# A change to a kernel

A Trainium2 kernel in raw Bass. Each change is traced through the code before it is run; then its result is given, and at the end why.

## The inputs

From the reference program:

~~~python
D_MODEL = 1024
BATCH = 1
SEQ = 512
DEPTH = 1
D_MIX = D_MODEL
DA_HEADS = 4
DA_HEAD_DIM = 64
DA_V_DIM = 2 * DA_HEAD_DIM
DA_WIDTH = DA_HEADS * DA_V_DIM
RW_HEAD = 64
RW_WIDTH = D_MIX - DA_WIDTH
RW_HEADS = RW_WIDTH // RW_HEAD
DECAY_LORA = 64
AAA_LORA = 64
GATE_LORA = 128
DA_COLS = 3 * DA_WIDTH
RW_COLS = 3 * RW_WIDTH + DECAY_LORA + AAA_LORA + GATE_LORA
IN_COLS = DA_COLS + RW_COLS
ROPE_THETA = 10000.0
Q_BLOCK = 128
N_EXPERTS = 32
TOP_K = 4
D_FF = D_MODEL
SWIGLU_ALPHA = 1.702
SWIGLU_LIMIT = 7.0
MOE_BLOCK = 128
NORM_EPS = 1e-5
GN_EPS = 64e-5
kernel_name = "hybrid_diffattn_rwkv7_moe"
F32 = jnp.float32
_drawn_inputs = setup_inputs
def setup_inputs(seed: int = 0) -> dict:
    key = jax.random.key(seed)
    ks = jax.random.split(key, 32)
    L = DEPTH
    nrm = lambda k, shape, scale: jax.random.normal(k, shape, F32) * scale
    uni = lambda k, shape, lo, hi: jax.random.uniform(k, shape, F32, lo, hi)
    return {
        'x': nrm(ks[0], (BATCH, SEQ, D_MODEL), 1.0),
        'positions': jnp.broadcast_to(jnp.arange(SEQ, dtype=jnp.int32), (BATCH, SEQ)),
        'attn_norm_w': 1.0 + nrm(ks[1], (L, D_MODEL), 0.02),
        'w_in': nrm(ks[2], (L, D_MODEL, IN_COLS), D_MODEL ** -0.5),
        'shift_mu': uni(ks[3], (L, RW_COLS), 0.0, 1.0),
        'lambda_q1': nrm(ks[4], (L, DA_HEAD_DIM), 0.1),
        'lambda_k1': nrm(ks[5], (L, DA_HEAD_DIM), 0.1),
        'lambda_q2': nrm(ks[6], (L, DA_HEAD_DIM), 0.1),
        'lambda_k2': nrm(ks[7], (L, DA_HEAD_DIM), 0.1),
        'subln_w': 1.0 + nrm(ks[8], (L, DA_V_DIM), 0.02),
        'rw_w0': uni(ks[9], (L, RW_WIDTH), -6.0, 0.0),
        'rw_w2': nrm(ks[10], (L, DECAY_LORA, RW_WIDTH), 0.1 * DECAY_LORA ** -0.5),
        'rw_a0': nrm(ks[11], (L, RW_WIDTH), 0.5),
        'rw_a2': nrm(ks[12], (L, AAA_LORA, RW_WIDTH), AAA_LORA ** -0.5),
        'rw_g2': nrm(ks[13], (L, GATE_LORA, RW_WIDTH), GATE_LORA ** -0.5),
        'rw_k_k': 0.85 + nrm(ks[14], (L, RW_WIDTH), 0.02),
        'rw_k_a': 1.0 + nrm(ks[15], (L, RW_WIDTH), 0.02),
        'rw_r_k': nrm(ks[16], (L, RW_HEADS, RW_HEAD), 0.1),
        'rw_lnx_w': 1.0 + nrm(ks[17], (L, RW_WIDTH), 0.02),
        'rw_lnx_b': nrm(ks[18], (L, RW_WIDTH), 0.01),
        'w_out': nrm(ks[19], (L, D_MIX, D_MODEL), D_MIX ** -0.5),
        'ffn_norm_w': 1.0 + nrm(ks[20], (L, D_MODEL), 0.02),
        'router_w': nrm(ks[21], (L, D_MODEL, N_EXPERTS), D_MODEL ** -0.5),
        'router_b': nrm(ks[22], (L, N_EXPERTS), 0.01),
        'mlp1_w': nrm(ks[23], (L, N_EXPERTS, D_MODEL, 2 * D_FF), D_MODEL ** -0.5),
        'mlp1_b': nrm(ks[24], (L, N_EXPERTS, 2 * D_FF), 0.01),
        'mlp2_w': nrm(ks[25], (L, N_EXPERTS, D_FF, D_MODEL), D_FF ** -0.5),
        'mlp2_b': nrm(ks[26], (L, N_EXPERTS, D_MODEL), 0.01),
        'final_norm_w': 1.0 + nrm(ks[27], (D_MODEL,), 0.02),
    }
def setup_inputs(seed=0):
    import zlib
    import numpy as np
    out = dict(_drawn_inputs(seed))
    spreads = {}
    factors = {'rw_w2': 4.49,
     'rw_k_k': 3.197,
     'rw_k_a': 3.497,
     'rw_lnx_w': 3.203,
     'rw_lnx_b': 4.143,
     'mlp1_b': 8.0,
     'mlp2_b': 8.0,
     'final_norm_w': 3.118}
    for name, (base, spread) in spreads.items():
        noise = np.random.default_rng([zlib.crc32(name.encode()), seed]).standard_normal(out[name].shape)
        drawn = base * np.exp(spread * noise) if base else spread * noise
        out[name] = __import__('jax').numpy.asarray(drawn.astype(out[name].dtype))
    for name, factor in factors.items():
        out[name] = (out[name] * factor).astype(out[name].dtype)
    return out
~~~

## The kernel

This version passes the check below. Parts that the changes do not touch are left out, as marked.

~~~python
from contextlib import ExitStack
import numpy as np
import concourse.bass as bass
from concourse import mybir
F32 = mybir.dt.float32
F32R = mybir.dt.float32r
I32 = mybir.dt.int32
U32 = mybir.dt.uint32
ALU = mybir.AluOpType
ACT = mybir.ActivationFunctionType
AX = mybir.AxisListType
P = 128
D = 1024
S = 512
NT = S // P
KT = D // P
IN_TILES = 26
HEADS = 4
# ... lines 19 to 26 left out
TURNS = EXPERTS + 1
# ... lines 28 to 30 left out
NATIVE = (6, 10)
FIRST_NATIVE = (6, 9)
# ... lines 33 to 36 left out
LAST_COL, RANK_COLS = 3, 5
# ... lines 38 to 41 left out
DOWN = 4
STREAM = EXPERTS * PIECES
OUT_ORDER = (0, 4, 1, 5, 2, 6, 3, 7)
READY = 6
# ... lines 46 to 48 left out
RING = 4
ALPHA = 1.702
SILU_MAX = float(ALPHA * 7.0 / (1.0 + np.exp(-ALPHA * 7.0)))
ROUNDS = S // HALF
LIST_ROWS = ROUNDS * P * EXPERTS
# ... lines 54 to 105 left out
        self.sem, self.names, self.next = sem, list(names), 0
# ... lines 107 to 116 left out
def build_program(nc, d, out):
    _, at = constant_tables()
    with ExitStack() as top:
        def sb(stack, name, shape, dt=F32):
            return stack.enter_context(nc.sbuf_tensor(name, shape, dt))
        def two_views(name, stack, shape):
# ... lines 123 to 125 left out
        def sem(name):
            return top.enter_context(nc.semaphore(name))
        psum = top.enter_context(nc.psum_tensor("psum", [P, 8, 512], F32))
        cst = sb(top, "cst", [P, d["cst"].shape[1]])
        cols = sb(top, "cols", [P, d["cols"].shape[1]])
        stat = sb(top, "stat", [P, 64])
        def con(name, a=0, b=None):
            lo, hi = at[name]
            return cst[:, lo + a:(lo + b if b is not None else hi)]
        ident = con("ident")
        def bank(n, a=0, b=512, rows=slice(0, P)):
            return psum[rows, n, a:b]
        h2_dram = nc.dram_tensor("h2_rows", (S, D), F32, kind="Internal").ap()
        sum_dram = nc.dram_tensor("sum_rows", (S, D), F32, kind="Internal").ap()
        list_dram = nc.dram_tensor("slot_lists", (LIST_ROWS, 2), F32, kind="Internal").ap()
        rank = sb(top, "rank", [P, NT, EXPERTS])
        rank_at = sb(top, "rank_of_place", [P, NT, RANK_COLS])
        expert_at = sb(top, "expert_of_place", [P, EXPERTS], I32)
        pick_at = sb(top, "pick_of_place", [P, TURNS])
        place_of_expert = sb(top, "place_of_expert", [P, EXPERTS])
        info = sb(top, "info", [P, NT, 2], F32R)
        flags = sb(top, "flags", [P, ROUNDS], I32)
# ... lines 148 to 158 stand in the diff
            down_b = sb(late, "down_bias", [P, D], F32R)
            turned = sb(late, "gates_turned", [P, S], F32R)
# ... lines 161 to 167 stand in the diff
            with ExitStack() as st:
                experts(nc, d, sb, sem, st, g, route, con, ident, psum, bank, out)
ORDER = ([24, 25, 16, 12, 20]
# ... lines 171 to 191 left out
              + [f"ex{lv}_0", f"ex{lv}_1"] + [[], [], ["er"], ["bon", "shade"], []][lv] + [f"max{lv - 1}"]]
           + ["rl3", "nl3", "a3", "eg", "eh", "e_q"] + [f"z{c}" for c in range(1, 8)]
           + ["o_out", "y_n", "ot1", "ot2"])
# ... lines 195 to 200 stand in the diff
    s_cst_rest = sem("rest_of_cst_loaded")
    s_cst, s_cols, s_lam, s_pos = sem("cst_loaded"), sem("cols_loaded"), sem("lam_loaded"), sem("pos_loaded")
# ... lines 203 to 205 left out
    s_xt, s_hh, s_hl = sem("x_turned"), sem("h_hi"), sem("h_lo")
# ... lines 207 to 216 left out
    pall = home[:, 0:6 * (S + 1)].rearrange("p (a s) -> p a s", a=6)
    cosb = home[:, 6 * (S + 1):6 * (S + 1) + S]
    sinb = home[:, 6 * (S + 1) + S:6 * (S + 1) + 2 * S]
# ... lines 220 to 224 left out
    shared, shared_r = g["two_views"]("inputs_then_w_out", st, [P, 8, S])
# ... lines 226 to 273 left out
    x_v = d["x"][0].rearrange("(t p) c -> p t c", p=P)
# ... lines 275 to 281 left out
    def flat(a):
        return a.rearrange("p a b -> p (a b)")
# ... lines 284 to 299 left out
    def par(j, n):
        return cols[:, first + j * NPAR + n:first + j * NPAR + n + 1]
    @block.sync
    def _(sp):
        for t in range(NT):
            if not t:
                sp.dma_start(cst[:, 0:P + 1], d["cst"][:, 0:P + 1]).then_inc(s_cst, 16)
            sp.dma_start(work[:, t, :], x_v[:, t, :]).then_inc(s_x[t], 16)
        for n in range(IN_TILES):
            if n == 2:
                sp.dma_start(cst[:, P + 1:], d["cst"][:, P + 1:]).then_inc(s_cst_rest, 16)
            if n >= 2:
                sp.wait_ge(s_wlo, n - 1)
            sp.dma_start(w_raw[:, n % 2], w_v[:, :, ORDER[n] * P:(ORDER[n] + 1) * P]).then_inc(s_w[n % 2], 16)
            if n == 2:
                sp.dma_start(lj[:, 0].rearrange("p j n -> p (j n)"), d["w2a2"]).then_inc(s_lora, 16)
                sp.dma_start(lj[:, 1].rearrange("p j n -> p (j n)"), d["g2"]).then_inc(s_lora, 16)
        for i, k in enumerate(OUT_ORDER):
            if i < 2:
                sp.wait_ge(s_wlo, IN_TILES + i - 1)
# ... lines 320 to 330 stand in the diff
        nc.gpsimd.dma_start(posi[:], d["positions"].to_broadcast([P, S])).then_inc(s_pos, 16)
        nc.gpsimd.dma_start(lam[:].rearrange("p a b -> p (a b)"), d["lam"].to_broadcast([P, 256])).then_inc(s_lam, 16)
        nc.gpsimd.dma_start(rwf[:], d["router_w"][0].rearrange("(p k) e -> p k e", p=P)).then_inc(s_router, 16)
        nc.gpsimd.dma_start(rb[:], d["router_b"].to_broadcast([P, EXPERTS])).then_inc(s_router, 16)
# ... lines 335 to 353 left out
        for dst, shift in ((ang, 0.25), (turns, 0.0)):
            chain(nc.gpsimd.tensor_scalar(cosb[:], sinb[:], float(1 / two_pi), shift, ALU.mult, ALU.add))
            chain(nc.gpsimd.tensor_scalar(cosb[:], cosb[:], 12582912.0, None, ALU.add))
            chain(nc.gpsimd.tensor_scalar(cosb[:], cosb[:], 12582912.0, None, ALU.subtract))
# ... lines 358 to 368 left out
        nc.gpsimd.dma_start(g["list_dram"].rearrange("(p r) w -> p r w", p=P), empty).then_inc(s_emptied, 16)
        pool.wait_ge(s_emptied, 16)
        for j in range(HEADS):
# ... lines 372 to 374 left out
                pool.wait_ge(AC.sem, AC.reached(j - 1, f"o_copy{NT - 1}"))
            for a in range(0, P, CH // 2):
# ... lines 377 to 382 stand in the diff
            act.wait_ge(s_w[n % 2], 16 * (n // 2 + 1))
            if n >= 3:
                act.wait_ge(s_prod, n - 2)
            nc.scalar.activation(w_hi[:, n % 3], w_raw[:, n % 2], ACT.Copy).then_inc(s_whi, 1)
# ... lines 387 to 394 left out
        def split_out(i):
            n = IN_TILES + i
            act.wait_ge(s_w[n % 2], 16 * (n // 2 + 1))
            if i < READY:
                act.wait_ge(s_prod, min(n - 2, IN_TILES))
            else:
                act.wait_ge(PE.sem, PE.reached(HEADS - 1, "t_v"))
                act.wait_ge(DV.sem, DV.reached(HEADS - 1, "bon"))
            nc.scalar.activation(w_out_part(i, False), w_out_raw(i), ACT.Copy).then_inc(s_whi, 1)
        def raise_o(i):
            if i < READY:
                act.wait_ge(DV.sem, DV.reached(HEADS - 2, "ot2"))
            else:
                act.wait_ge(DV.sem, DV.reached(HEADS - 1, "o_out" if i == READY else "ot2"))
            nc.scalar.activation(o_hi[i], o_t[:, OUT_ORDER[i], :], ACT.Copy).then_inc(s_oh, 1)
# ... lines 410 to 415 left out
        for t in range(NT):
            act.wait_ge(s_x[t], 16)
            nc.scalar.activation(squares[t], work[:, t, :], ACT.Square, accum_out=stat[:, t:t + 1]).then_inc(s_sq, 1)
            act.wait_ge(s_sq, t + 1)
            nc.scalar.activation(stat[:, 4 + t:5 + t], stat[:, t:t + 1], ACT.Sqrt, bias=stat[:, 63:64], scale=1.0 / D).then_inc(s_sd, 1)
# ... lines 421 to 424 left out
        for k in range(KT):
            act.wait_ge(s_xt, k + 1)
            nc.scalar.activation(h_hi[:, k, :], bank(k), ACT.Copy, scale=cols[:, k:k + 1]).then_inc(s_hh, 1)
# ... lines 428 to 447 left out
        nc.scalar.activation(stat[:, 18:20], stat[:, 16:18], ACT.Exp).then_inc(s_lex, 1)
        for j in range(HEADS):
            more = j < HEADS - 1
# ... lines 451 to 468 left out
            nc.scalar.activation(sg_w[:], bank(2), ACT.Sigmoid, bias=par(j, 3)).then_inc(AC.sem, AC.step("sig_w"))
# ... lines 470 to 472 left out
            nc.scalar.activation(aa[:], bank(3), ACT.Sigmoid, bias=par(j, 4)).then_inc(AC.sem, AC.step("sig_a"))
# ... lines 474 to 481 left out
            nc.scalar.activation(khat[:], aa[:], ACT.Identity, scale=par(j, 6), bias=less(j, 6)).then_inc(AC.sem, AC.step("keep"))
# ... lines 483 to 493 left out
            if more:
                split(n0 + 3)
            else:
                split_out(0)
                raise_o(0)
                raise_o(1)
                split_out(1)
# ... lines 501 to 518 stand in the diff
            nc.scalar.activation(kh[:].rearrange("p a b -> p (a b)"), bank(0), ACT.Copy).then_inc(AC.sem, AC.step("e_khat"))
# ... lines 520 to 529 stand in the diff
            output_copied(2)
# ... lines 531 to 538 stand in the diff
            exponents(3)
            for h in range(2):
                act.wait_ge(PE.sem, PE.reached(j, f"wu{h}"))
# ... lines 542 to 545 left out
            nc.scalar.activation(ast[:, 28:32], ast[:, 24:28], ACT.Ln, bias=con("eps"), scale=1.0 / P).then_inc(AC.sem, AC.step("o_log"))
# ... lines 547 to 552 left out
            if more:
                copy_out(n0 + 4)
                split(n0 + 7)
            else:
                split_out(6)
# ... lines 558 to 560 left out
            nc.scalar.activation(ysq[:].rearrange("p (c n) -> p c n", c=2), psum[:, 0:2, 0:256], ACT.Square).then_inc(AC.sem, AC.step("y_sq"))
            if more:
# ... lines 563 to 567 left out
            nc.scalar.activation(yr[:], bank(7), ACT.Ln, bias=con("gn_eps"), scale=1.0 / CH).then_inc(AC.sem, AC.step("y_log"))
            act.wait_ge(AC.sem, AC.reached(j, "y_log"))
            nc.scalar.activation(yr[:], yr[:], ACT.Exp, scale=-0.5).then_inc(AC.sem, AC.step("y_rs"))
        raise_o(7)
        for t in range(NT):
            if t >= 2:
                act.wait_ge(s_ss, t - 1)
            act.wait_ge(s_x2, t + 1)
            nc.scalar.activation(flat(w_raw[:, t % 2]), x[:, t, :], ACT.Square, accum_out=stat[:, 24 + t:25 + t]).then_inc(s_ss, 1)
        act.wait_ge(s_ss, NT)
        nc.scalar.activation(stat[:, 28:32], stat[:, 24:28], ACT.Sqrt, bias=con("eps"), scale=1.0 / D).then_inc(s_root, 1)
    @block.vector
    def _(dve):
        def split(n):
            dve.wait_ge(s_whi, n + 1)
            nc.vector.tensor_tensor(w_lo[:, n % 3], w_raw[:, n % 2], w_hi[:, n % 3].bitcast(F32), ALU.subtract).then_inc(s_wlo, 1)
        def split_out(i):
            dve.wait_ge(s_whi, IN_TILES + i + 1)
            nc.vector.tensor_tensor(w_out_part(i, True), w_out_raw(i), w_out_part(i, False).bitcast(F32), ALU.subtract).then_inc(s_wout_lo[i], 1)
        def lower_o(i):
            if not i:
                dve.wait_ge(s_emptied, 16)
            dve.wait_ge(s_oh, i + 1)
            nc.vector.tensor_tensor(o_lo(i), o_t[:, OUT_ORDER[i], :], o_hi[i].bitcast(F32), ALU.subtract).then_inc(s_ol, 1)
# ... lines 592 to 598 stand in the diff
        for t in range(NT):
            dve.wait_ge(s_sd, t + 1)
            nc.vector.reciprocal(stat[:, 8 + t:9 + t], stat[:, 4 + t:5 + t]).then_inc(s_rstd, 1)
            dve.wait_ge(s_rstd, t + 1)
            nc.vector.tensor_scalar(work[:, t, :], work[:, t, :], stat[:, 8 + t:9 + t], None, ALU.mult).then_inc(s_xn, 1)
        split(0)
        split(1)
        for k in range(KT):
            dve.wait_ge(s_hh, k + 1)
            nc.vector.scalar_tensor_tensor(h_lo[:, k, :], bank(k), cols[:, k:k + 1], h_hi[:, k, :].bitcast(F32),
                                           ALU.mult, ALU.subtract).then_inc(s_hl, 1)
        split(2)
        nc.vector.tensor_scalar(rest[:], cols[:, first:first + HEADS * NPAR], -1.0, 1.0, ALU.mult, ALU.add).then_inc(s_rest, 1)
        dve.wait_ge(s_cst_rest, 16)
        nc.vector.tensor_copy(masks[:, 0, :], ident)
        nc.vector.tensor_copy(masks[:, 1, :], con("causal")).then_inc(s_rest, 1)
        dve.wait_ge(s_lam, 16)
        for n in range(2):
            if n:
                dve.wait_ge(s_lam1, n)
            nc.vector.tensor_tensor_reduce(lamp[:], lam[:, 2 * n, :], lam[:, 2 * n + 1, :], 1.0, 0.0, ALU.mult, ALU.add,
                                           stat[:, 16 + n:17 + n]).then_inc(s_lam1, 1)
        dve.wait_ge(s_router, 48)
        nc.vector.tensor_tensor(rwf[:], rwf[:], scale[:].rearrange("p (k a) -> p k a", a=1).to_broadcast([P, KT, EXPERTS]), ALU.mult).then_inc(s_scaled, 1)
        for n, dst in ((0, sq), (1, aa)):
            split(3 + n)
            dve.wait_ge(s_out, n + 1)
            nc.vector.tensor_tensor(w3[:, n, :], tile_of(n, 0), tile_of(n), ALU.subtract).then_inc(s_set2, 1)
# ... lines 627 to 634 left out
        for j in range(HEADS):
            more = j < HEADS - 1
# ... lines 637 to 640 left out
            def largest(i):
                dve.wait_ge(PE.sem, PE.reached(j, f"score{i}"))
                nc.vector.tensor_reduce(ast[:, 2 * i:2 * i + 2], psum[:, 6:8, 0:(i + 1) * P], AX.X, ALU.max, negate=True).then_inc(
# ... lines 644 to 692 left out
            for h in range(2):
# ... lines 694 to 697 left out
                nc.vector.tensor_tensor(xx[:, h].rearrange("p t a c -> p (t a) c"),
                                        con("stack").rearrange("p (o n) -> p o n", o=1).to_broadcast([P, 2 * NT, CH]),
                                        t1[:, h].rearrange("p t a c -> p (t a) c"), ALU.subtract).then_inc(DV.sem, DV.step(f"x1b{h}"))
# ... lines 701 to 707 left out
            def level_added(lv):
                for h in range(2):
                    dve.wait_ge(PE.sem, PE.reached(j, f"x{lv}_{h}"))
                    src = bank(2 + h).rearrange("p (t a c) -> p t a c", a=2, c=CH)
                    if lv < 4:
                        nc.vector.tensor_tensor(xx[:, h], xx[:, h], src, ALU.subtract).then_inc(DV.sem, DV.step(f"ex{lv}_{h}"))
                    else:
                        nc.vector.tensor_tensor(xx[:, h, :, 1, :], xx[:, h, :, 1, :], src[:, :, 1, :], ALU.subtract).then_inc(
# ... lines 716 to 727 left out
            if more:
                split(n0 + 3)
            else:
                split_out(0)
# ... lines 732 to 735 left out
            own("ks")
            for a, group, dst in rope:
# ... lines 738 to 753 stand in the diff
                nc.vector.tensor_tensor(stat[:, 20:21], stat[:, 19:20], stat[:, 18:19], ALU.subtract).then_inc(s_lam1, 1)
                dve.wait_ge(s_lam1, 4)
# ... lines 756 to 761 stand in the diff
                split(n0 + 4)
            else:
                split_out(2)
            dve.wait_ge(PE.sem, PE.reached(j, "mr"))
# ... lines 766 to 796 stand in the diff
                add_part(1)
            dve.wait_ge(PE.sem, PE.reached(j, "chunk"))
            nc.vector.tensor_tensor(gt[:].rearrange("p (t c) k -> p c t k", c=2), psum[:, 0:2, 0:256].rearrange("p c (t k) -> p c t k", k=64),
# ... lines 800 to 802 left out
            nc.vector.tensor_tensor(hp[:].rearrange("p (t c) k -> p c t k", c=2),
                                    psum[:, 0:2, 256:512].rearrange("p c (t k) -> p c t k", k=64),
                                    decay_end.to_broadcast([P, 2, NT, 64]), ALU.mult).then_inc(DV.sem, DV.step("eh"))
            dve.wait_ge(PE.sem, PE.reached(j, "q"))
            nc.vector.tensor_tensor(qt.rearrange("p t (c k) -> p c t k", c=2), psum[:, 2:4, 0:NT * CH].rearrange("p c (t k) -> p c t k", k=CH),
# ... lines 808 to 814 left out
            if more:
                split(n0 + 7)
            else:
                split_out(6)
# ... lines 819 to 821 left out
            nc.vector.tensor_scalar(o_t[:, j, :], bank(6), cols[:, first + HEADS * NPAR:first + 1 + HEADS * NPAR], 1.0 - LAM_INIT,
                                    ALU.mult, ALU.mult).then_inc(DV.sem, DV.step("o_out"))
            dve.wait_ge(AC.sem, AC.reached(j, "y_rs"))
            nc.vector.tensor_tensor(kk.rearrange("p (t c k) -> p c t k", c=2, k=CH), psum[:, 0:2, 0:256].rearrange("p c (t k) -> p c t k", k=CH),
# ... lines 826 to 831 left out
            nc.vector.tensor_tensor(o_t[:, HEADS + j, :], kk, bonus, ALU.add).then_inc(DV.sem, DV.step("ot2"))
        split_out(7)
        lower_o(6)
        dve.wait_ge(s_oh, KT)
# ... lines 836 to 841 stand in the diff
    def _(pe):
        pe.wait_ge(s_cst, 16)
        for t in range(NT):
            pe.wait_ge(s_xn, t + 1)
            for k in range(KT):
                last = nc.tensor.transpose(bank(k, t * P, t * P + P), work[:, t, k * P:(k + 1) * P], ident)
                if t == NT - 1:
                    last.then_inc(s_xt, 1)
# ... lines 850 to 885 left out
        for j in range(HEADS):
            more = j < HEADS - 1
# ... lines 888 to 1120 left out
        pe.wait_ge(s_ol, READY + 1)
# ... lines 1122 to 1140 left out
def output_and_route(nc, d, sb, sem, st, g, con, ident, psum, bank):
    x, stat, o_t, rank, info, flags, raw, bias, rows, rwf, rb = (g[k] for k in ("x", "stat", "o_t", "rank", "info", "flags", "raw", "bias", "bias_rows", "rwf", "rb"))
    rank_at, expert_at, pick_at = g["rank_at"], g["expert_at"], g["pick_at"]
# ... lines 1144 to 1146 left out
    s_turn, s_xt, s_log, s_rt = sem("x2_turned"), [sem(f"x2_turned_copied{t}") for t in range(NT)], sem("logits_ready"), sem("route_steps")
    s_ones = sem("ones_copied")
    s_info, s_exp, s_mask, s_rank, s_max = sem("index_columns"), sem("gate_exp"), sem("choice_mask"), sem("ranks_ready"), sem("logit_maxima")
    s_bl, s_bh, s_bias, s_z = sem("bias_loaded"), sem("bias_hi"), sem("bias_split"), sem("bias_zeroed")
# ... lines 1151 to 1153 left out
    bias_raw = rows[:, RING - 1, 0:D]
    down_raw = rows[:, RING - 1, D:2 * D]
    x2t = sb(st, "x2t", [P, KT, S])
# ... lines 1157 to 1159 left out
    before, ones = counting[:, 0, :], counting[:, 1, :]
# ... lines 1161 to 1189 left out
    place_of_expert = g["place_of_expert"]
    s_cols, s_keys, s_sorted = sem("counts_by_row"), sem("places_by_row"), sem("places_in_all_rows")
    def flat(t):
        return psum[:, 2 * t:2 * t + 2, :].rearrange("p b n -> p (b n)")
    def route_sync(sp):
        for n in range(4):
            sp.dma_start(bias_raw[32 * n:32 * n + 32, :], d["mlp1_b"][0][:, (n // 2) * D:(n // 2 + 1) * D]).then_inc(s_bl, 16)
# ... lines 1197 to 1210 stand in the diff
        pool.wait_ge(s_log, NT)
        g["zero_rows"]()
        pool.wait_ge(s_store, 16 * NT)
    def route_scalar(act):
        def copied(t):
# ... lines 1216 to 1232 stand in the diff
        nc.vector.memset(info[:].bitcast(F32), 0.0)
        nc.vector.memset(pick_at[:], 0.0)
# ... lines 1235 to 1241 left out
        nc.vector.tensor_copy(info[:, :, 0:1], r1[:, 16:20].rearrange("p (t a) -> p t a", a=1))
        chain(nc.vector.memset(r1[:, 30:31], 0.0))
        dve.sem_inc(s_info, 1)
        def normed(t):
            nc.vector.scalar_tensor_tensor(h2[:, t, :], x[:, t, :], stat[:, 32 + t:33 + t], fw[:], ALU.mult, ALU.mult).then_inc(s_h2, 1)
        def choose(t):
            dve.wait_ge(s_log, t + 1)
            chain(nc.vector.scalar_tensor_tensor(lg[:, t, :], bank(t, 0, EXPERTS), stat[:, 32 + t:33 + t], rb[:], ALU.mult, ALU.add))
            chain(nc.vector.max(top8[:, t, :], lg[:, t, :]))
# ... lines 1251 to 1274 stand in the diff
        dve.wait_ge(s_mask, 1)
        chain(nc.vector.tensor_scalar(hidden[:], mask, 1e6, -1e6, ALU.mult, ALU.add))
        dve.wait_ge(s_rank, 1)
        ranks = bank(5, 0, NT * EXPERTS).rearrange("p (t e) -> p t e", e=EXPERTS)
        nc.vector.tensor_tensor(rank_at[:, :, 0:1], hidden[:, :, 0:1], ranks[:, :, 0:1], ALU.add)
        chain(nc.vector.tensor_tensor(rank[:], hidden[:], ranks, ALU.add))
# ... lines 1281 to 1290 left out
        nc.vector.tensor_tensor(stacked[:, :, 1:4:2, :], gates[:].rearrange("p t (a e) -> p t a e", a=1).to_broadcast([P, NT, 2, EXPERTS]),
                                stacked[:, :, 0:4:2, :].bitcast(F32), ALU.subtract).then_inc(s_gates, 1)
# ... lines 1293 to 1296 left out
        def rank_of(col):
            place = col if col < LAST_COL else EXPERTS - RANK_COLS + col
            chain(nc.vector.scalar_tensor_tensor(at_place[:, col - 1], over_tokens(place_of_expert[:]), float(place), rank[:], ALU.is_equal, ALU.mult))
            chain(nc.vector.tensor_reduce(rank_at[:, :, col:col + 1].rearrange("p t n -> p (t n)"), at_place[:, col - 1], AX.X, ALU.add))
        g["rank_of"] = rank_of
        e32 = slice(0, EXPERTS)
# ... lines 1303 to 1307 left out
        nc.vector.tensor_scalar(r1[e32, 23:24], r1[e32, 22:23], WIDE - 0.5, None, ALU.is_gt)
        chain(nc.vector.tensor_scalar(sort_rhs[e32, 0:EXPERTS], con("rank_of_place")[e32, :], r1[e32, 22:23], None, ALU.is_equal))
# ... lines 1310 to 1318 stand in the diff
        def spread_places():
            dve.wait_ge(s_sorted, 1)
            chain(nc.vector.tensor_copy(place_of_expert[:], bank(4, 160, 192)))
            nc.vector.tensor_copy(expert_at[:], bank(4, 128, 160)).then_inc(g["s_order"], 1)
            nc.vector.tensor_scalar(pick_at[:, 0:EXPERTS], bank(4, 128, 160), con("lane"), None, ALU.is_equal).then_inc(g["s_order"], 1)
            chain(nc.vector.tensor_scalar(twice[:], bank(4, 192, 224), 1.0, None, ALU.add))
        g["spread_places"] = spread_places
        def raise_flags():
            chain(nc.vector.tensor_tensor(twice[:], twice[:], bank(5, NT * EXPERTS, (NT + 1) * EXPERTS), ALU.mult))
            chain(nc.vector.tensor_reduce(r1[:, 20:21], twice[:], AX.X, ALU.max))
            chain(nc.vector.tensor_tensor(flags[:], r1[:, 20:21].to_broadcast([P, ROUNDS]), con("limits"), ALU.is_gt))
# ... lines 1330 to 1332 left out
        def list_slots():
            chain(nc.vector.memset(entry[:], 0.0))
            nc.vector.tensor_copy(entry[:, :, :, 0], con("token").rearrange("p (t k) -> p t k", k=1).to_broadcast([P, NT, 4]))
            chain(nc.vector.scalar_tensor_tensor(key[:], rank[:], float(EXPERTS), over_tokens(place_of_expert[:]), ALU.mult, ALU.add))
# ... lines 1337 to 1345 left out
    def route_tensor(pe):
        def turn(t):
            for k in range(KT):
                last = nc.tensor.transpose(bank(2 * t + k // 4, (k % 4) * P, (k % 4) * P + P), x[:, t, :].rearrange("p (c k) -> p k c", k=KT)[:, k, :], ident)
            last.then_inc(s_turn, 1)
        def logits(t):
            pe.wait_ge(s_xt[t], 1)
# ... lines 1353 to 1361 stand in the diff
        blocks = mask_r[:].rearrange("p t e -> p (t e)")
        nc.tensor.matmul(bank(5, 0, (NT + 1) * EXPERTS), before, blocks, start=True, stop=False)
# ... lines 1364 to 1367 left out
        for t in range(NT):
            last = nc.tensor.matmul(bank(4, 256, 258, slice(0, EXPERTS)), mask_r[:, t, :], ones[:, 0:2], start=t == 0, stop=t == NT - 1)
# ... lines 1370 to 1373 left out
        for t in range(NT):
            last = nc.tensor.transpose(bank(3, t * P, t * P + P),
                                       stacked[:, t].rearrange("p c e -> p (c e)").bitcast(F32), ident)
        last.then_inc(s_gturn, 1)
        pe.wait_ge(s_keys, 1)
        e32 = slice(0, EXPERTS)
        nc.tensor.matmul(bank(4, 128, 160), con("lane")[e32, :].to_broadcast([EXPERTS, P]), sort_rhs[e32, 0:EXPERTS], start=True, stop=True)
        nc.tensor.matmul(bank(4, 160, 224), ones[e32, :].bitcast(F32), sort_rhs[e32, EXPERTS:3 * EXPERTS], start=True, stop=True).then_inc(s_sorted, 1)
    return dict(sync=route_sync, gpsimd=route_gpsimd, scalar=route_scalar, vector=route_vector, tensor=route_tensor)
def place(b, p):
    if isinstance(b, int) and b == 0:
# ... lines 1385 to 1394 left out
def experts(nc, d, sb, sem, st, g, route, con, ident, psum, bank, out):
    rank_at, expert_at, pick_at, info, flags, raw, bias, s_raw = (g[k] for k in ("rank_at", "expert_at", "pick_at", "info", "flags", "raw", "bias", "s_raw"))
    x, stat, o_t, sum_dram, down_b, turned = (g[k] for k in ("x", "stat", "o_t", "sum_dram", "down_b", "turned"))
    hi, lo = g["hi"], g["lo"]
# ... lines 1399 to 1419 left out
    s_gi, s_this, s_gath = sem("gather_index_ready"), sem("scatter_index_ready"), g["s_gath"]
# ... lines 1421 to 1455 left out
    def made(p, natives=NATIVE):
        return 2 if p + 1 in natives else 1
# ... lines 1458 to 1479 left out
    def _(sp):
        def load(r, b, p, e, native_before=False):
            slot = raw_slot(b, p)
            if native_before:
                sp.wait_ge(s_used, r * STREAM + (place(b, p) + 1 + RING - RAW))
            else:
                sp.wait_ge(s_lo, r * STREAM + (place(b, p) + 1))
            src = down_rows(d, e, p) if p < DOWN else gate_up_rows(d, e, p - DOWN)
            sp.dma_start(raw[:, slot].rearrange("p r n -> p (r n)"), src).then_inc(s_raw[slot], 16)
        def rest(r):
# ... lines 1490 to 1493 left out
            sp.wait_ge(g["s_order"], 1)
# ... lines 1495 to 1511 left out
            for n, t in enumerate(LAST_ROWS):
                sp.wait_ge(s_o, r * NT + (n + 1))
                sp.dma_start(out[0, t * P:(t + 1) * P, :], final[t][:]).then_inc(s_out, 16)
        route["sync"](sp)
        rest(0)
        with sp.Fori(1, ROUNDS) as r:
            flag = sp.value_load(flags[0:1, bass.ds(r, 1)])
            with sp.If(flag == 1):
# ... lines 1520 to 1522 left out
                sp.wait_ge(s_out, (r * NT + NT) * 16)
                sp.sem_inc(s_part, 1)
        sp.wait_ge(s_out, NT * 16)
    @block.gpsimd
    def _(pool):
# ... lines 1528 to 1534 left out
        pool.wait_ge(g["s_kept"], 16 * NT)
        pool.sem_inc(s_stored, 1)
        pool.sem_inc(s_blank, 1)
        def gather(r, m, half=False):
# ... lines 1539 to 1549 left out
            nc.gpsimd.indirect_dma_start(xg[rows, :], None, g["h2_dram"], bass.IndirectOffsetOnAxis(gath_i[rows, 0:1], 0),
                                         bounds_check=S - 1, oob_is_err=False).then_inc(s_gath, 16)
# ... lines 1552 to 1612 left out
    def _(act):
        act.sem_inc(s_y, 1)
        act.sem_inc(s_sig, 1)
        def split(r, b, p, done=1):
            n = r * STREAM + (place(b, p) + 1)
            act.wait_ge(s_raw[raw_slot(b, p)], (r * (STREAM // RAW) + raw_fills(b, p)) * 16)
            act.wait_ge(s_used, n)
            nc.scalar.activation(hi[:, p % RING], raw[:, raw_slot(b, p)].rearrange("p r n -> p (r n)"), ACT.Copy).then_inc(s_hi, done)
# ... lines 1621 to 1637 left out
        def y_small(r, e, b):
# ... lines 1639 to 1641 left out
            nc.scalar.activation(sg[top_half, :], psum[low_half, 0:2, :].rearrange("p b n -> p (b n)"), ACT.Copy, scale=this_g[low_half, 0:1]).then_inc(s_ylow, 2)
# ... lines 1643 to 1657 left out
        def y_out(r, e, b):
# ... lines 1659 to 1661 left out
            nc.scalar.activation(ys[:], psum[:, 0:2, :].rearrange("p b n -> p (b n)"), ACT.Copy, scale=this_g[:, 0:1]).then_inc(s_y, 1)
        def pick_bias(r, m, half=False):
            if not isinstance(m, int) or m:
                act.wait_ge(g["s_order"], 2)
            column = con("pick")[:, 0:1] if isinstance(m, int) and not m else pick_at[:, bass.ds(m, 1)]
            if half:
                nc.scalar.activation(pick_small[:, 0:HALF], column.to_broadcast([P, HALF]), ACT.Copy).then_inc(s_pick, 1)
            else:
                nc.scalar.activation(pick[:], column.to_broadcast([P, P]), ACT.Copy).then_inc(s_pick, 1)
        def first_split():
# ... lines 1672 to 1679 stand in the diff
            for p in range(PIECES):
                if p == 3 and act_small:
                    move_low(r, b - 1, b - 1, PIECES - 1)
                if not (up_small and p in NATIVE):
                    split(r, b, p, made(p) if up_small else 1)
# ... lines 1685 to 1707 left out
                        a_hi(r, b - 1, 1, 3)
        def run(r):
# ... lines 1710 to 1716 stand in the diff
                    x_hi(r, 0, 0, 7)
                    x_whole(r, 0, 1, 6)
                    x_hi(r, 0, 1, 6)
# ... lines 1720 to 1751 left out
            nc.scalar.activation(y_hi[0], psum[:, 0:2, :].rearrange("p b n -> p (b n)"), ACT.Copy, scale=gate_last[0]).then_inc(s_y, 1)
# ... lines 1753 to 1755 left out
            nc.scalar.activation(y_hi[1], psum[:, 4:6, :].rearrange("p b n -> p (b n)"), ACT.Copy, scale=gate_last[1]).then_inc(s_y, 1)
            nc.scalar.activation(stat[:, 52:53], con("eps"), ACT.Sqrt)
            for n, t in enumerate(LAST_ROWS):
                act.wait_ge(s_add, r * NT + (n + 1))
                nc.scalar.activation(final[t][:], x[:, t, :], ACT.Square, accum_out=stat[:, 40 + t:41 + t]).then_inc(s_ss, 1)
                act.wait_ge(s_ss, r * NT + (n + 1))
                nc.scalar.activation(stat[:, 44 + t:45 + t], stat[:, 40 + t:41 + t], ACT.Sqrt, bias=con("eps"), scale=1.0 / D).then_inc(s_sd, 1)
# ... lines 1763 to 1767 left out
    def _(dve):
# ... lines 1769 to 1772 left out
        def select(r, m):
# ... lines 1774 to 1781 left out
            else:
                nc.vector.tensor_tensor(sel[:], con("slot").rearrange("p (a n) -> p a n", a=1).to_broadcast([P, NT, P]),
                                        rank_at[:, :, m:m + 1].to_broadcast([P, NT, P]), ALU.is_equal).then_inc(s_sel, 1)
# ... lines 1785 to 1794 left out
        def split(r, b, p, done=1):
            dve.wait_ge(s_hi, r * STREAM + (place(b, p) + 1))
            nc.vector.tensor_tensor(lo[:, p % RING], raw[:, raw_slot(b, p)].rearrange("p r n -> p (r n)"),
                                    hi[:, p % RING].bitcast(F32), ALU.subtract).then_inc(s_lo, done)
        def x_small(r, m):
            dve.wait_ge(s_xh, (r * TURNS + m) * 2 + 2)
            nc.vector.tensor_tensor(xh[:, :, HALF:P], halves(bank(2)), xh[:, :, 0:HALF].bitcast(F32), ALU.subtract).then_inc(s_xl, 2)
        def a_small(r, e, from_bank):
            dve.wait_ge(s_ah, (r * EXPERTS + e) * 2 + 2)
            nc.vector.tensor_tensor(ah[:, :, HALF:P], halves(bank(from_bank)), ah[:, :, 0:HALF].bitcast(F32), ALU.subtract).then_inc(s_al, 2)
# ... lines 1805 to 1825 left out
        def x_lo(r, m, q, from_bank=3):
            dve.wait_ge(s_xh, (r * TURNS + m) * 2 + (q + 1))
            x4 = xh[:, 4 * q:4 * q + 4, :].rearrange("p a b -> p (a b)")
            nc.vector.tensor_tensor(xl[:, 4 * q:4 * q + 4, :].rearrange("p a b -> p (a b)"), bank(from_bank), x4.bitcast(F32),
                                    ALU.subtract).then_inc(s_xl, 1)
        def a_lo(r, e, h, from_bank=2):
            dve.wait_ge(s_ah, (r * EXPERTS + e) * 2 + (h + 1))
            a4 = ah[:, 4 * h:4 * h + 4, :].rearrange("p a b -> p (a b)")
            nc.vector.tensor_tensor(al[:, 4 * h:4 * h + 4, :].rearrange("p a b -> p (a b)"), bank(from_bank), a4.bitcast(F32),
                                    ALU.subtract).then_inc(s_al, 1)
# ... lines 1836 to 1875 left out
        def run(r):
# ... lines 1877 to 1937 left out
            nc.vector.tensor_scalar(rank_at[:, :, 2:RANK_COLS], rank_at[:, :, 2:RANK_COLS], float(-HALF), None, ALU.add).then_inc(s_round, 1)
            def y_rest(n, first):
                dve.wait_ge(s_y, r * EXPERTS + (EXPERTS + n))
                nc.vector.scalar_tensor_tensor(y_lo[n], psum[:, first:first + 2, :].rearrange("p b n -> p (b n)"), gate_last[n],
                                               y_hi[n].bitcast(F32), ALU.mult, ALU.subtract).then_inc(s_yl, 1)
# ... lines 1943 to 1945 left out
            def finish(n):
                t = LAST_ROWS[n]
                dve.wait_ge(s_sd, r * NT + (n + 1))
                nc.vector.reciprocal(stat[:, 48 + t:49 + t], stat[:, 44 + t:45 + t]).then_inc(s_rs, 1)
# ... lines 1950 to 1952 left out
                nc.vector.scalar_tensor_tensor(final[t][:], x[:, t, :], stat[:, 48 + t:49 + t], fw[:], ALU.mult, ALU.mult).then_inc(s_o, 1)
# ... lines 1954 to 1966 left out
    def _(pe):
# ... lines 1968 to 1985 left out
        def turn_x(r, m, q, into):
            if q == 0:
                pe.wait_ge(s_gath, (r * TURNS + m) * 16 + 16)
# ... lines 1989 to 2033 left out
        def turn_x_small(r, m):
            pe.wait_ge(s_gath, (r * TURNS + m) * 16 + 16)
# ... lines 2036 to 2111 left out
        def up(r, b, act):
            if isinstance(b, int) and b == 0 and isinstance(r, int):
                pe.wait_ge(g["s_gates_copied"], 1)
                pe.wait_ge(g["s_bias"], 3)
# ... lines 2116 to 2227 left out
~~~

## The check

Each version is built for the chip and then run in the instruction-level simulator with its race detector on. The run must end, and the outputs must be finite and agree with the reference within bounds. A version can fail by a data race, a semaphore race, a deadlock, NaN or inf, wrong values, a read of memory that it has not written, or a refusal by the build. The simulator fills memory that was never written with NaN and refuses most reads of bytes that still belong to an earlier tile.

## Change 1, to the kernel above

~~~diff
--- before.py
+++ after.py
@@ -148,11 +148,12 @@
         rwf = sb(top, "rw_scaled", [P, KT, EXPERTS])
         rb = sb(top, "rb", [P, EXPERTS])
         router = dict(rwf=rwf, rb=rb, scale=sb(top, "ffn_norm_cols", [P, KT]))
+        s_kept = sem("x2_kept")
         o_t, o_low = two_views("o_t", top, [P, 2 * HEADS, S])
         home = sb(top, "x_home", [P, 6 * (S + 1) + 2 * S])
         x = home[:, 0:NT * D].rearrange("p (t n) -> p t n", n=D)
         with ExitStack() as st:
-            front(nc, d, sb, sem, st, dict(cst=cst, cols=cols, stat=stat, o_t=o_t, list_dram=list_dram, o_low=o_low, two_views=two_views, home=home, x=x, **router), con, ident, psum, bank)
+            front(nc, d, sb, sem, st, dict(cst=cst, cols=cols, stat=stat, o_t=o_t, list_dram=list_dram, o_low=o_low, two_views=two_views, home=home, x=x, sum_dram=sum_dram, s_kept=s_kept, **router), con, ident, psum, bank)
         with ExitStack() as late:
             raw = sb(late, "w_pieces", [P, RAW, 2, D])
             bias = sb(late, "bias", [P, D], F32R)
@@ -161,7 +162,7 @@
             hi = sb(late, "w_pieces_hi", [P, RING, 2 * D], F32R)
             bias_rows, lo = two_views("bias_rows", late, [P, RING, 2 * D])
             s_raw, s_gath = [sem(f"piece_loaded{p}") for p in range(RAW)], sem("rows_gathered")
-            g = dict(x=x, hi=hi, lo=lo, bias_rows=bias_rows, rwf=rwf, rb=rb, stat=stat, o_t=o_t, rank=rank, rank_at=rank_at, expert_at=expert_at, pick_at=pick_at, s_order=sem("places_ordered"), s_counts=sem("counts_ready"), place_of_expert=place_of_expert, info=info, flags=flags, h2_dram=h2_dram, sum_dram=sum_dram, s_kept=sem("x2_kept"),
+            g = dict(x=x, hi=hi, lo=lo, bias_rows=bias_rows, rwf=rwf, rb=rb, stat=stat, o_t=o_t, rank=rank, rank_at=rank_at, expert_at=expert_at, pick_at=pick_at, s_order=sem("places_ordered"), s_counts=sem("counts_ready"), place_of_expert=place_of_expert, info=info, flags=flags, h2_dram=h2_dram, sum_dram=sum_dram, s_kept=s_kept,
                      raw=raw, bias=bias, down_b=down_b, turned=turned, s_raw=s_raw, s_gath=s_gath, list_dram=list_dram, s_listed=sem("slots_listed"), s_gates_copied=sem("gates_turned_copied"))
             with ExitStack() as st:
                 route = output_and_route(nc, d, sb, sem, st, g, con, ident, psum, bank)
@@ -195,6 +196,7 @@
 def front(nc, d, sb, sem, st, g, con, ident, psum, bank):
     cst, cols, stat, o_t, home, x, rwf, rb, scale = (g[k] for k in ("cst", "cols", "stat", "o_t", "home", "x", "rwf", "rb", "scale"))
     s_router, s_wout_lo = sem("router_loaded"), [sem(f"w_out_lo{i}") for i in range(KT)]
+    s_xr_first = sem("first_x_loaded_again")
     s_xr, s_oh, s_ol, s_ol_last, s_scaled = sem("x_loaded_again"), sem("o_hi"), sem("o_lo"), sem("last_o_lo"), sem("router_scaled")
     s_folded, s_fold, s_acc, s_x2, s_ss, s_root = (sem("parts_projected"), sem("parts_added"), sem("out_projected"), sem("x2_ready"),
                                                  sem("x2_squared"), sem("x2_deviation"))
@@ -320,11 +322,13 @@
             else:
                 sp.wait_ge(s_wout_lo[i - 2], 1)
             sp.dma_start(w_out_raw(i), w_out_v[:, k, :]).then_inc(s_w[i % 2], 16)
-            if i == 2:
+            if i == READY - 1:
                 sp.wait_ge(PE.sem, PE.reached(HEADS - 1, "v_turn"))
                 sp.wait_ge(DV.sem, DV.reached(HEADS - 1, "ks"))
-                for t in (2, 3, 0, 1):
+                for t in (2, 3):
                     sp.dma_start(x[:, t, :], x_v[:, t, :]).then_inc(s_xr, 16)
+        for t in (0, 1):
+            sp.dma_start(x[:, t, :], x_v[:, t, :]).then_inc(s_xr_first, 16)
     @block.gpsimd
     def _(pool):
         nc.gpsimd.dma_start(cols[:], d["cols"]).then_inc(s_cols, 16)
@@ -377,6 +381,9 @@
                 b = a ^ (CH // 2)
                 nc.gpsimd.dma_start(sc[a:a + CH // 2, :, :], pall[b:b + CH // 2, 0:2, 1:S + 1]).then_inc(s_swapped, 16)
         pool.wait_ge(s_swapped, 64 * HEADS)
+        for t in range(NT):
+            pool.wait_ge(s_x2, t + 1)
+            nc.gpsimd.dma_start(g["sum_dram"][t * P:(t + 1) * P, :], x[:, t, :]).then_inc(g["s_kept"], 16)
     @block.scalar
     def _(act):
         def split(n):
@@ -501,18 +508,20 @@
                 raise_o(2)
                 raise_o(3)
             copy_out(n0 + 2)
+            if not more:
+                split_out(2)
             exponents(0)
             act.wait_ge(PE.sem, PE.reached(j, "v_turn"))
             nc.scalar.activation(vm[:].rearrange("p a b -> p (a b)"), tile_bank(n0 + 2), ACT.Copy).then_inc(AC.sem, AC.step("v_major"))
             if more:
                 split(n0 + 4)
-            else:
-                split_out(2)
             weights_turned(0)
             output_copied(0)
             if more:
                 split(n0 + 5)
             else:
+                raise_o(4)
+                raise_o(5)
                 split_out(3)
             exponents(1)
             act.wait_ge(PE.sem, PE.reached(j, "t_khat"))
@@ -520,10 +529,10 @@
             weights_turned(1)
             output_copied(1)
             if not more:
-                raise_o(4)
-                raise_o(5)
                 split_out(4)
             exponents(2)
+            if not more:
+                split_out(5)
             act.wait_ge(PE.sem, PE.reached(j, "t_v"))
             nc.scalar.activation(vt[:].rearrange("p a b -> p (a b)"), bank(0), ACT.Copy).then_inc(AC.sem, AC.step("e_v"))
             weights_turned(2)
@@ -531,8 +540,6 @@
             if more:
                 copy_out(n0 + 3)
                 split(n0 + 6)
-            else:
-                split_out(5)
             act.wait_ge(PE.sem, PE.reached(j, "akv"))
             nc.scalar.activation(rh[:, :, :, 64:128].rearrange("p h t c -> p (h t) c"),
                                  bank(2).rearrange("p (u c) -> p u c", c=64), ACT.Copy).then_inc(AC.sem, AC.step("e_akv"))
@@ -592,7 +599,7 @@
         def add_part(f):
             t, c = divmod(FOLD_ORDER[f], 2)
             dve.wait_ge(s_folded, f + 1)
-            dve.wait_ge(s_xr, 16 * NT)
+            dve.wait_ge(s_xr, 32)
             part = x[:, t, c * 512:(c + 1) * 512]
             nc.vector.tensor_tensor(part, bank(4 + f % 2), part, ALU.add).then_inc(s_fold, 1)
         nc.vector.memset(stat[:, 63:64], NORM_EPS).then_inc(s_set2, 1)
@@ -738,16 +745,12 @@
                 nc.vector.tensor_tensor(dst[:], dst[:], sc[:, group, :], ALU.add).then_inc(DV.sem, DV.step(a))
             own("k")
             level_added(1)
-            if not more:
-                lower_o(0)
-                lower_o(1)
-                split_out(1)
-                lower_o(2)
-                lower_o(3)
             dve.wait_ge(PE.sem, PE.reached(j, "mk"))
             for h in range(2):
                 nc.vector.tensor_tensor(ak[:, h].rearrange("p t a c -> p t (a c)"), bank(h).rearrange("p (t n) -> p t n", n=P),
                                         over_tiles(con("mask_k")), ALU.mult).then_inc(DV.sem, DV.step(f"ek{h}"))
+            if not more:
+                split_out(1)
             largest(0)
             if not j:
                 dve.wait_ge(s_lex, 1)
@@ -756,6 +759,9 @@
                 nc.vector.tensor_scalar(stat[:, 21:22], stat[:, 20:21], -LAM_INIT, None, ALU.add).then_inc(s_lam1, 1)
                 dve.wait_ge(s_lam1, 5)
             level_masked(2)
+            if not more:
+                lower_o(0)
+                lower_o(1)
             weights(0)
             level_added(2)
             if more:
@@ -766,31 +772,35 @@
             nc.vector.tensor_tensor(ab[:, :, :, 1, :], psum[:, 0:2, 0:NT * CH].rearrange("p h (t c) -> p h t c", c=CH),
                                     con("mask_b2").rearrange("p (a b n) -> p a b n", a=1, b=1).to_broadcast([P, 2, NT, CH]),
                                     ALU.mult).then_inc(DV.sem, DV.step("er"))
+            if not more:
+                lower_o(2)
+                lower_o(3)
             largest(1)
             level_masked(3)
+            if not more:
+                split_out(3)
             weights(1)
             level_added(3)
-            if not more:
-                split_out(3)
             dve.wait_ge(PE.sem, PE.reached(j, "bonus"))
             nc.vector.tensor_tensor(bonus, bank(1), v_, ALU.mult).then_inc(DV.sem, DV.step("bon"))
             own("bon")
             nc.vector.scalar_tensor_tensor(bonus, bonus, par(j, 9), gate[:], ALU.add, ALU.mult).then_inc(DV.sem, DV.step("shade"))
+            if not more:
+                lower_o(4)
+                lower_o(5)
             largest(2)
             level_masked(4)
+            if not more:
+                split_out(4)
             weights(2)
             level_added(4)
             if more:
                 split(n0 + 5)
-            else:
-                lower_o(4)
-                lower_o(5)
-                split_out(4)
+            if not more:
+                split_out(5)
             largest(3)
             if more:
                 split(n0 + 6)
-            else:
-                split_out(5)
             weights(3)
             if not more:
                 add_part(0)
@@ -836,6 +846,7 @@
         nc.vector.tensor_tensor(o_lo(KT - 1), o_t[:, OUT_ORDER[KT - 1], :], o_hi[KT - 1].bitcast(F32), ALU.subtract).then_inc(s_ol_last, 1)
         for t in range(NT):
             dve.wait_ge(s_acc, t + 1)
+            dve.wait_ge(s_xr_first, 32)
             first_bank = FINAL_BANKS[2 * t]
             nc.vector.tensor_tensor(x[:, t, :], psum[:, first_bank:first_bank + 2, :].rearrange("p b n -> p (b n)"), x[:, t, :], ALU.add).then_inc(s_x2, 1)
     @block.tensor
@@ -1197,14 +1208,14 @@
         for n in range(4):
             sp.dma_start(down_raw[32 * n:32 * n + 32, :], d["mlp2_b"][0]).then_inc(s_dl, 16)
         for p in range(RAW):
+            if p == 3:
+                sp.wait_ge(g["s_gath"], 16)
             sp.dma_start(raw[:, p].rearrange("p r n -> p (r n)"), gate_up_rows(d, 0, p)).then_inc(g["s_raw"][p], 16)
     def route_gpsimd(pool):
         nc.gpsimd.dma_start(fw[:], d["ffn_norm_w"].to_broadcast([P, D])).then_inc(s_fw, 16)
         nc.gpsimd.tensor_copy(before, con("before"))
         nc.gpsimd.tensor_copy(ones, con("ones"))
         nc.gpsimd.tensor_scalar(mask_r[:, NT, :], con("ones", 0, EXPERTS), 0.0, None, ALU.mult).then_inc(s_ones, 1)
-        for t in range(NT):
-            nc.gpsimd.dma_start(g["sum_dram"][t * P:(t + 1) * P, :], x[:, t, :]).then_inc(g["s_kept"], 16)
         for t in range(NT):
             pool.wait_ge(s_h2, t + 1)
             nc.gpsimd.dma_start(g["h2_dram"][t * P:(t + 1) * P, :], h2[:, t, :]).then_inc(s_store, 16)
@@ -1216,17 +1227,18 @@
             act.wait_ge(s_turn, t + 1)
             nc.scalar.activation(x2t[:, :, t * P:(t + 1) * P], flat(t).rearrange("p (k c) -> p k c", c=P), ACT.Copy).then_inc(s_xt[t], 1)
         nc.scalar.activation(stat[:, 52:53], con("eps"), ACT.Exp)
-        copied(0)
-        copied(2)
+        for t in range(NT):
+            copied(t)
         act.wait_ge(s_bup, 1)
         nc.scalar.activation(bias[:], bias_raw, ACT.Copy).then_inc(s_bh, 1)
         act.wait_ge(s_dl, 64)
         nc.scalar.activation(down_b[:], down_raw, ACT.Copy).then_inc(s_dh, 1)
+        g["first_split"]()
         act.wait_ge(s_max, 1)
         for t in range(NT):
             last = nc.scalar.activation(eg[:, t, :], lg[:, t, :], ACT.Exp, bias=r1[:, t:t + 1])
         last.then_inc(s_exp, 1)
-        g["first_split"]()
+        g["first_bias"]()
         act.wait_ge(s_gturn, 1)
         nc.scalar.activation(gates_t[:], bank(3), ACT.Copy).then_inc(g["s_gates_copied"], 1)
     def route_vector(dve):
@@ -1251,24 +1263,22 @@
             chain(nc.vector.tensor_scalar(r1[:, t:t + 1], top8[:, t, 0:1], -1.0, None, ALU.mult))
             chain(nc.vector.memset(top8[:, t, 4:8], 3e38))
             nc.vector.match_replace(rest[:, t, :], top8[:, t, :], lg[:, t, :], -3e38)
-        def copied(t):
-            dve.wait_ge(s_turn, t + 1)
-            nc.vector.tensor_copy(x2t[:, :, t * P:(t + 1) * P], flat(t).rearrange("p (k c) -> p k c", c=P)).then_inc(s_xt[t], 1)
         chain(nc.vector.reciprocal(stat[:, 32:36], stat[:, 28:32]))
-        copied(1)
         dve.wait_ge(s_fw, 16)
         normed(0)
-        copied(3)
+        normed(1)
         dve.wait_ge(s_bl, 64)
         up = bias_raw.rearrange("p (n two) -> p n two", two=2)[:, :, 1]
         nc.vector.tensor_scalar(up, up, 1.0, None, ALU.add).then_inc(s_bup, 1)
-        normed(1)
+        normed(2)
+        normed(3)
         choose(0)
         choose(1)
+        dve.wait_ge(s_bh, 1)
+        for rows in (slice(32, 64), slice(96, 128)):
+            nc.vector.tensor_tensor(bias[rows, :], bias_raw[rows, :], bias[rows, :].bitcast(F32), ALU.subtract).then_inc(s_bias, 1)
         choose(2)
-        normed(2)
         choose(3)
-        normed(3)
         chain(nc.vector.memset(r1[:, 31:32], 0.0))
         dve.sem_inc(s_max, 1)
         nc.vector.tensor_tensor(mask_r[:, 0:NT, :], lg[:], rest[:], ALU.not_equal).then_inc(s_mask, 1)
@@ -1310,9 +1320,6 @@
         nc.vector.tensor_scalar(sort_rhs[e32, 2 * EXPERTS:3 * EXPERTS], con("pick")[e32, :], r1[e32, 23:24], None, ALU.mult)
         chain(nc.vector.tensor_tensor_reduce(above[e32, :], sort_rhs[e32, 0:EXPERTS], con("experts")[e32, :], 1.0, 0.0, ALU.mult, ALU.add, r1[e32, 24:25]))
         nc.vector.tensor_scalar(sort_rhs[e32, EXPERTS:2 * EXPERTS], con("pick")[e32, :], r1[e32, 24:25], None, ALU.mult).then_inc(s_keys, 1)
-        dve.wait_ge(s_bh, 1)
-        for rows in (slice(32, 64), slice(96, 128)):
-            nc.vector.tensor_tensor(bias[rows, :], bias_raw[rows, :], bias[rows, :].bitcast(F32), ALU.subtract).then_inc(s_bias, 1)
         dve.wait_ge(s_dh, 1)
         rows = slice(2 * EXPERTS, 4 * EXPERTS)
         nc.vector.tensor_tensor(down_b[rows, :], down_raw[rows, :], down_b[rows, :].bitcast(F32), ALU.subtract).then_inc(s_bias, 1)
@@ -1353,9 +1360,11 @@
             for k in range(KT):
                 last = nc.tensor.matmul(bank(t, 0, EXPERTS), x2t[:, k, t * P:(t + 1) * P], rwf[:, k, :], start=k == 0, stop=k == KT - 1)
             last.then_inc(s_log, 1)
-        for t in range(NT):
+        for t in range(3):
             turn(t)
-        for t in range(NT):
+        logits(0)
+        turn(3)
+        for t in range(1, NT):
             logits(t)
         pe.wait_ge(s_ones, 1)
         pe.wait_ge(s_mask, 1)
@@ -1672,8 +1681,10 @@
             nc.scalar.activation(stat[:, 54:55], con("eps"), ACT.Silu)
             pick_bias(0, 0)
             nc.scalar.activation(pick_small[:, HALF:P], con("eps").to_broadcast([P, HALF]), ACT.Copy, scale=0.0)
+        def first_pieces():
             split(0, 0, DOWN)
-        g["first_split"] = first_split
+            split(0, 0, DOWN + 1, made(DOWN + 1, FIRST_NATIVE))
+        g["first_bias"], g["first_split"] = first_split, first_pieces
         route["scalar"](act)
         def steady(r, b, part):
             up_small, act_small, down_small = (small(b, -n, part) for n in range(3))
@@ -1710,7 +1721,7 @@
             if not isinstance(r, int):
                 pick_bias(r, 0)
             for p in range(DOWN, PIECES):
-                if p not in FIRST_NATIVE and (p > DOWN or not isinstance(r, int)):
+                if p not in FIRST_NATIVE and (p > DOWN + 1 or not isinstance(r, int)):
                     split(r, 0, p, made(p, FIRST_NATIVE))
                 if p == 5:
                     x_whole(r, 0, 0, 7)
~~~

### Trace

1. Inventory, in diff order.
 - build: `s_kept` is created before `front`; `sum_dram` and `s_kept` go into front's dict.
 - front: new semaphore `s_xr_first`.
 - sync: reload of `x` tiles 2, 3 moves from i==2 to i==5, on `s_xr`; tiles 0, 1 load after the loop, on `s_xr_first`.
 - gpsimd: the four `sum_dram` stores move into front, behind `s_x2`.
 - scalar, last head: `split_out(2)`, `raise_o(4)`, `raise_o(5)`, `split_out(5)` move earlier.
 - vector, last head: `lower_o` and `split_out` calls move; `add_part` waits 32; the final loop adds `s_xr_first`.
 - route: raw loads from slot 3 on wait for `s_gath`; all x2 turns are copied by ACT; `normed`, the bias split and `first_split` move; PE issues `logits(0)` before `turn(3)`.
 - experts: pieces 4 and 5 are split in the early helper, and the loop skips both for r = 0.

2. New names. `s_kept = sem("x2_kept")` stands before the call of `front`, and the later dict uses the same object. `sum_dram` is made above. `g["sum_dram"]` and `g["s_kept"]` exist inside `front`. `first_bias` and `first_split` are set just before `route["scalar"](act)`. All names resolve; one more semaphore is held, and the total cannot be formed.

3. Reload of x. Does x overwrite live data? `home` holds pall at columns 0..3077, cosb at 3078..3589 and sinb from 3590; x tile 2 is 2048..3071, tile 3 is 3072..4095, and tiles 0, 1 are 0..2047. Before the first reload sync still waits for `v_turn` and `ks` of the last head, now at i=5. Tiles 0 and 1 are issued later on the same sequencer, so the same waits hold before their issue.

4. Reads of x. `s_xr` now receives two increments of 16, so `wait_ge(s_xr, 32)` means both DMAs landed. The final loop waits `s_xr_first` 32 before reading x[:, 0], again the full sum of two. The open question is whether `add_part` touches tile 0 or 1: `FOLD_ORDER` is left out. The names and the old load order (2, 3, 0, 1) agree with folding tiles 2 and 3 only, but the table itself is not printed.

5. Sync progress. Load i waits `s_wout_lo[i - 2]`: i=5 waits DVE's `split_out(3)`, i=7 waits `split_out(5)`. The first x load is behind i=5, and `add_part(0)` follows `weights(3)`, well after DVE's `split_out(3)`. Tiles 0, 1 come behind `split_out(5)`, which precedes the final loop. No cycle.

6. ACT/DVE cycle check.
 - ACT `split_out(2)` now stands before `exponents(0)`. It needs load 2, hence DVE `split_out(0)`, which precedes `largest(0)` in DVE order. Anything DVE needed before that already came before `exponents(0)` in ACT order, if exponents(0) consumes largest(0) as the names say.
 - ACT `split_out(3)` needs DVE `split_out(1)`, now before `largest(0)`.
 - ACT `split_out(4)` needs DVE `split_out(2)`, between `level_added(2)` and `largest(1)`.
 - ACT `split_out(5)`, after `exponents(2)`, needs DVE `split_out(3)`, now before `weights(1)`.
 - In the other direction, DVE `split_out(3)` needs the ACT one, which is ahead of `exponents(1)`; `split_out(4)` is ahead of `exponents(2)`; `split_out(5)` is ahead of DVE `largest(3)`, and its ACT half needs only `largest(2)`.
 These all close. The PE stream in between is left out; if PE waited for a low part early, the later `lower_o(2)` behind `mr` could matter, and no printed line shows such a wait.

7. Counts. `s_whi` is still raised in order 2, 3, 4, 5 and `s_oh` in order 0..5, so the waits `IN_TILES + i + 1` and `i + 1` name the same producers. `s_prod` for i=2 is min(26, 26) and for i=5 is 26. `raise_o(4)` and `raise_o(5)` need `ot2` of head 2, already past. Where `o_hi[4]`, `o_lo(4)` and part 5 live is left out, so an alias freed only by the old position cannot be excluded; the retained `s_prod` wait does cover a part placed over the product inputs.

8. `sum_dram` stores. Pool waits `s_x2` ≥ t+1, raised by the DVE add that writes x[:, t], so each store reads finished rows; formerly the block boundary gave this. In experts pool still waits `s_kept` ≥ 64 before `s_stored`. Four DMAs give exactly 64. x is in `top`, so it outlives front. Closed by `pool.wait_ge(s_x2, t + 1)`.

9. Route PE and PSUM. turn(t) uses banks 2t and 2t+1, logits(t) uses bank t. logits(0) into bank 0 waits `s_xt[0]`, the ACT copy of banks 0, 1. logits(1) is in bank 1, read by the same copy. logits(2), (3) are in banks 2, 3, read by copied(1), already waited. turn(3) uses banks 6, 7, untouched by the others. `s_turn` reaches 4 after logits(0), which needs only copied(0) at `s_turn` 1: no cycle. The DVE `copied` calls lose only `s_turn` waits and the ACT loop takes over both `s_xt` increments, one each.

10. Route DVE. `s_bh` is awaited between choose(1) and choose(2); ACT reaches the bias copy after four turn copies and `s_bup`, which DVE raised earlier. `s_log` for choose(1) needs `s_xt[1]`, also available. `s_bias` still counts 1, 2, then 3 for `down_b`. With `normed(3)` gone from behind choose(3), does the mask read `rest` too early? `chain(nc.vector.memset(r1[:, 31:32], 0.0))` still stands between match_replace and the mask operation, and `chain` makes DVE wait for that memset's increment, which covers the earlier match_replace.

11. Early pieces. Route loads pieces DOWN+p into slots p: 4, 5, 6 are issued for p=0..2 before the new wait, provided `raw_slot` maps the same way. The early helper needs only pieces 4 and 5. `made(5, (6, 9))` gives 2, since 6 is native, the same increment the loop gave. The loop condition `p > DOWN + 1` drops 5 for r=0 and keeps it for later rounds, so `s_hi` is neither doubled nor short. Piece 5 needs `s_used` ≥ place+1; RING is 4, hi slot 1 is distinct from slot 0. The initial increment of `s_used` is left out. If it came only after PE's routing, the split before `s_exp` would block; no printed line says so.

12. Wait on `s_gath`. Does the first gather need slot 3? ACT's first split of piece 7 comes after p==5's `x_whole(r, 0, 0, 7)`, which works on the gathered rows, and pieces 4, 5 are already loaded. Pool's first gather needs routing and stored h2, whose printed inputs are not raw slots 3 on. `turn_x` uses the same value 16 for m=0. Index steps before the gather are left out, but sync's loads of raw slots 3 on do not feed them.

13. Weighing: no printed line breaks. The riskiest new access is the late reload of x tiles 0 and 1, closed by `dve.wait_ge(s_xr_first, 32)`. What remains rests on left-out lines, among them `FOLD_ORDER`, the buffers of `o_hi` and `o_lo`, and the start of `s_used`. Forecast: the version should pass, with a hang or a data race as the residual risks.

Verdict before the run: it passes the check (chance of passing: 75 in 100).

### Result

The version passed the check. It also gave the right result on a Trainium2 chip.

## Why change 1 passed

A near version deadlocked:

~~~text
DeadlockException: Deadlock detected!
simulate(): machine quiescent with 37 timeline(s) still parked — deadlock:
  core 0 I-10063: parked on SemWait { wait: SyncWait { sync_type: semaphore, id: 201, ant_name: Some("piece_hi"), wait_mode: sem_ge_imm, wait_value: Some(384), wait_reg: None }, receive_overhead_ns: 7 }
  core 0 I-12790: parked on SemWait { wait: SyncWait { sync_type: semaphore, id: 201, ant_name: Some("piece_hi"), wait_mode: sem_ge_imm, wait_value: Some(384), wait_reg: None }, receive_overhead_ns: 29 }
[cut]
~~~

From that version to this one:

~~~diff
--- before.py
+++ after.py
@@ -1684,5 +1684,5 @@
         def first_pieces():
             split(0, 0, DOWN)
-            split(0, 0, DOWN + 1)
+            split(0, 0, DOWN + 1, made(DOWN + 1, FIRST_NATIVE))
         g["first_bias"], g["first_split"] = first_split, first_pieces
         route["scalar"](act)
~~~

The place that could most easily have broken is the ACT/DVE piece count `s_hi`. Piece 6 is in `FIRST_NATIVE = (6, 9)`, so ACT never splits it in turn 0; its increment must come with piece 5, through `.then_inc(s_hi, done)`. The change takes piece 5 out of the loop for r = 0 (`p > DOWN + 1`) and into `first_pieces`. There `made(DOWN + 1, FIRST_NATIVE)` is `made(5, (6, 9))`, and since 5 + 1 = 6 is native it gives 2, as the loop gave.

The near version wrote `split(0, 0, DOWN + 1)`, with the default `done=1`, so the total ends one short. DVE waits `r * STREAM + (place(b, p) + 1)`, and a missing increment lets later such waits be met one piece late, until no later piece exists. The message parks two instructions at `piece_hi` value 384, likely the last count of the stream in round 0: 32 experts times 12 pieces would be 384, though `PIECES` is not printed and `piece_hi` is likely `s_hi`. The only differing line is that call. The rule, that skipped native pieces must be credited on the preceding split, comes from the code; the message confirms the shortage. The near version on a chip: not run.

The trace in hindsight. The forecast was right. Step 11 decided it: `made(5, (6, 9))` gives 2, so `s_hi` is neither doubled nor short, which is just what the near version got wrong. The last step named the x reload as the riskiest access, while the near version broke at the count of step 11. The passing run settles the doubts left open: `FOLD_ORDER` (step 4), PE's order around the `lower_o` calls (step 6), the buffers of `o_hi` and `o_lo` (step 7), the start of `s_used` (step 11) and the index steps before the gather (step 12). Those points rested on left-out lines.

To carry over. When a split is moved out of a loop whose increments also credit skipped pieces, carry the increment amount with the call and recount the semaphore to the last wait: one missing increment can stay hidden until the end of the stream.
